# A change to a kernel

A Trainium2 kernel in raw Bass. Each change is traced through the code before it is run; then its result is given, and at the end why.

## The inputs

From the reference program:

~~~python
D_MODEL = 1024
BATCH = 1
SEQ = 512
DEPTH = 2
WIDTH_A = D_MODEL // 2
HEAD_DIM_A = 64
N_HEADS_A = WIDTH_A // HEAD_DIM_A
DILATED_BRANCHES = ((128, 1), (512, 4), (2048, 16))
ROPE_THETA = 10000.0
WIDTH_R = D_MODEL // 4
N_HEADS_R = 4
V_DIM_R = WIDTH_R // N_HEADS_R
QK_DIM_R = V_DIM_R // 2
RET_CHUNK = 128
WIDTH_G = D_MODEL // 4
N_HEADS_G = 4
V_DIM_G = WIDTH_G // N_HEADS_G
QK_DIM_G = V_DIM_G // 2
GLA_LOW_RANK = 16
GLA_TAU = 16.0
GLA_CHUNK = 64
MIX_WIDTH = WIDTH_A + WIDTH_R + WIDTH_G
PROJ_SIZES = (WIDTH_A, WIDTH_A, WIDTH_A,
              N_HEADS_R * QK_DIM_R, N_HEADS_R * QK_DIM_R, WIDTH_R, WIDTH_R,
              N_HEADS_G * QK_DIM_G, N_HEADS_G * QK_DIM_G, WIDTH_G, WIDTH_G, GLA_LOW_RANK)
PROJ_WIDTH = sum(PROJ_SIZES)
D_FF = 128 * ((8 * D_MODEL // 3 + 127) // 128)
CONV_WIDTH = 3
DEEPNORM_ALPHA = (2 * DEPTH) ** 0.25
DEEPNORM_BETA = (8 * DEPTH) ** -0.25
LN_EPS = 1e-5
HEAD_NORM_EPS = 1e-6
A_WIDTH = 512
A_CONV = 3
B_WIDTH = 512
def setup_inputs(seed=0):
    out = dict(first_inputs(seed))
    for name, value in second_inputs(seed + 1).items():
        if name != "x":
            out[name + "_2"] = value
    return out
def setup_inputs(seed=0):
    import zlib
    import numpy as np
    out = dict(_drawn_inputs(seed))
    spreads = {}
    factors = {'b_alpha': 5.006,
     'mix_scale': 3.635,
     'conv_b': 4.278,
     'ab_conv_b_bias_2': 5.798,
     'ab_ln_g_2': 2.968,
     'ab_ln_b_2': 7.905,
     'diff_lam_2': 2.88,
     'diff_norm_g_2': 3.28,
     'moe_br_g_2': 37.185,
     'moe_br_e_2': 21.751}
    for name, (base, spread) in spreads.items():
        noise = np.random.default_rng([zlib.crc32(name.encode()), seed]).standard_normal(out[name].shape)
        drawn = base * np.exp(spread * noise) if base else spread * noise
        out[name] = jnp.asarray(drawn.astype(out[name].dtype))
    for name, factor in factors.items():
        out[name] = (out[name] * factor).astype(out[name].dtype)
    return out
~~~

## The kernel

This version passes the check below. Parts that the changes do not touch are left out, as marked.

~~~python
from contextlib import ExitStack
import numpy as np
import concourse.bass as bass
from concourse import mybir
F32 = mybir.dt.float32
I32 = mybir.dt.int32
BF16 = mybir.dt.bfloat16
F32R = mybir.dt.float32r
ALU = mybir.AluOpType
ACT = mybir.ActivationFunctionType
AX_X = mybir.AxisListType.X
P = 128
SEQ = 512
D = 1024
DEPTH = 2
TT = SEQ // P
KD = D // P
BANK = 512
# ... lines 19 to 29 left out
D_FF = P * ((8 * D // 3 + P - 1) // P)
FT = D_FF // P
# ... lines 32 to 75 left out
class Phase:
    resting = []
    def __init__(self, nc, name):
        self.nc, self.name = nc, name
        self.stack = ExitStack()
        self.sems = []
# ... lines 82 to 85 left out
    def sb(self, name, shape, dt=F32):
        return self.stack.enter_context(self.nc.sbuf_tensor(f"{self.name}_{name}", shape, dt))
# ... lines 88 to 100 left out
class Chain:
    def __init__(self, eng, sem):
        self.eng, self.sem, self.n = eng, sem, 0
# ... lines 104 to 115 left out
class Weights:
    RING = 2
    SLOT = 2048
    def __init__(self, nc, G, name, loads):
        self.nc, self.G, self.loads = nc, G, loads
        sem = lambda n: nc.alloc_semaphore(f"{name}_{n}")
        self.loaded = [sem(f"w_loaded{r}") for r in range(self.RING)]
        self.high = sem("w_high")
        self.split = sem("w_split")
        self.used = sem("w_used")
        self.done = sem("w_done")
        self.sems = self.loaded + [self.high, self.split, self.used, self.done]
        self.issued = 0
    def load(self, eng, upto=None):
        while self.issued < min(upto or len(self.loads), len(self.loads)):
            s = self.issued
            if s >= self.RING:
                eng.wait_ge(self.split, s - self.RING + 1)
            raw = self.G["w_raw"][:, s % self.RING, :]
            for col, n, step, src in self.loads[s]:
                at = col % step
                to = raw[:, col - at:col - at + n * step].rearrange("p (k n) -> p k n", k=n)
                eng.dma_start(to[:, :, at:at + src.shape[2]], src).then_inc(self.loaded[s % self.RING], 16)
            self.issued += 1
# ... lines 140 to 151 left out
        self.nc.gpsimd.tensor_tensor(rounded(self.G["w_low"][:, r, 0:n]), self.G["w_raw"][:, r, 0:n], self.G["w_high"][:, r, 0:n],
                                     ALU.subtract).then_inc(self.split, 1)
# ... lines 154 to 156 left out
        self.nc.vector.tensor_tensor(rounded(self.G["w_low"][:, r, 0:n]), self.G["w_raw"][:, r, 0:n], self.G["w_high"][:, r, 0:n],
                                     ALU.subtract).then_inc(self.split, 1)
# ... lines 159 to 162 left out
    def split_slot(self, dve, s, last_user=None):
# ... lines 164 to 166 left out
        raw, high, low = [self.G[w][:, r, 0:n] for w in ("w_raw", "w_high", "w_low")]
# ... lines 168 to 178 left out
class Split:
    def __init__(self, nc, ph, G, turned, bank):
        self.nc, self.G, self.turned, self.bank = nc, G, turned, bank
        self.high, self.low = ph.sem("high_done"), ph.sem("low_done")
# ... lines 183 to 212 left out
        split = Split(nc, ph, G, transposed, lambda t, j: ps[2 * t + j])
# ... lines 214 to 269 left out
def project_weights(nc, l, G):
    w = lambda r0, r1, c0, c1: G["d"]["w_in"][bass.ds(l, 1), r0:r1, c0:c1].rearrange("o (k p) n -> p (o k) n", p=P)
    slots = []
    for chunk, step in zip(PROJ_CHUNKS, PROJ_STEPS):
        both = [k_slots(w, col, width, step=step) for col, width, _ in chunk]
        for half in range(2):
            at, loads = 0, []
# ... lines 277 to 282 left out
def project_phase(nc, l, G, S, weights):
# ... lines 284 to 296 left out
    SLOTS = 2
# ... lines 298 to 301 left out
    for i, job in enumerate(jobs):
        if job[2] == TM:
            first = SLOTS * job[0] + SLOTS + 1
# ... lines 305 to 325 left out
    with Phase(nc, f"project{l}") as ph:
        ph.sems += weights.sems
        raw = lambda r: S["Y"][:, r % 4, 0:SEQ]
# ... lines 329 to 365 left out
        def _(pe):
            def turn(r):
# ... lines 368 to 374 left out
                nc.tensor.matmul(ps[6 + r % 2][:, :], perm, raw(r), start=True, stop=True).then_inc(rotated, 1)
# ... lines 376 to 407 left out
        def _(act):
            chain = Chain(act, act_step)
            r = 0
            for i, (c, m, kind, col) in enumerate(jobs):
# ... lines 412 to 415 left out
                if kind == ROPE:
# ... lines 417 to 419 left out
                    nc.scalar.copy(raw(r), u[:, :]).then_inc(evacuated, 1)
# ... lines 421 to 442 left out
        def _(pool):
            pool.wait_ge(consts_loaded, 16)
            for r, i in enumerate(ropes):
# ... lines 446 to 449 left out
                nc.gpsimd.tensor_tensor(cosp(r), raw(r), cos, ALU.mult).then_inc(cos_done, 1)
# ... lines 451 to 501 left out
def dilated_phase(nc, l, G, S):
    order = lambda hp: range(TT) if hp % 2 == 0 else reversed(range(TT))
# ... lines 504 to 506 left out
        rows = G["w_raw"][:, :, :].rearrange("p r (j n) -> p (r j) n", n=SEQ)
# ... lines 508 to 618 left out
                nc.vector.tensor_tensor(S["Y"][:, t, 2 * hp * HD_A:2 * (hp + 1) * HD_A].rearrange("p (h e) -> p h e", e=HD_A),
                                        both[:, :, 0:HD_A], inv.to_broadcast([P, 2, HD_A]), ALU.mult).then_inc(out_done, 1)
# ... lines 621 to 651 left out
def mix_phase(nc, l, G, S, next_weights):
# ... lines 653 to 655 left out
    with Phase(nc, f"mix{l}") as ph:
# ... lines 657 to 686 left out
        ps, ident, c, Y = G["ps"], G["ident"], G["c"], S["Y"]
# ... lines 688 to 694 left out
        split = Split(nc, ph, G, turned, turn_bank)
# ... lines 696 to 785 left out
        def _(pool):
            for t in range(TT):
                pool.wait_ge(squared, t + 1)
                nc.gpsimd.tensor_tensor(Y[:, t, 0:512], Y[:, t, 0:512], S["scale"][:, 0:512], ALU.mult).then_inc(scaled, 1)
        @block.vector
        def _(dve):
# ... lines 792 to 820 left out
            def evacuate(t):
                dve.wait_ge(squared, TT + t + 1)
                V.tensor_tensor(Y[:, t, 512:1024], ps[t][:, :], S["gates"][:, t, :], ALU.mult).then_inc(evacuated, 1)
# ... lines 824 to 868 left out
ROW_TILES = Weights.SLOT // D
# ... lines 870 to 873 left out
class RowNorm:
    def __init__(self, nc, ph, G, product_done, rows, rows_loaded, squares, centred):
        self.nc, self.G, self.product_done = nc, G, product_done
        self.g_row, self.b_row = rows
        self.rows_loaded, self.squares, self.centred = rows_loaded, squares, centred
        self.total = ph.sb("total", [P, TT])
        self.less_mean = ph.sb("less_mean", [P, TT])
        self.square_sum = ph.sb("square_sum", [P, TT])
        self.std = ph.sb("std", [P, TT])
        self.rstd = ph.sb("rstd", [P, TT])
        self.summed = ph.sem("summed")
        self.total_done = ph.sem("total_done")
        self.mean_done = ph.sem("mean_done")
        self.squared = ph.sem("squared")
        self.std_done = ph.sem("std_done")
        self.inv_done = ph.sem("inv_done")
        self.centre_done = ph.sem("centre_done")
        self.normed = ph.sem("normed")
# ... lines 892 to 994 left out
        split = Split(nc, ph, G, turned, lambda t, j: ps[2 * t + j])
# ... lines 996 to 1050 left out
def ffn_weights(nc, l, G):
    up = lambda c: G["d"]["w_up"][bass.ds(l, 1), :, c:c + P].rearrange("o (k p) n -> p (o k) n", p=P)
    down = layer_rows(G["d"]["w_down"], l)
    loads = [[(0, KD, P, up(j * P)), (KD * P, KD, P, up(D_FF + j * P))] for j in range(FT)]
# ... lines 1055 to 1061 left out
def ffn_phase(nc, l, G, weights, g_dram, b_dram, next_weights):
    MOD_STEPS = FT - 4
    DOWN_SLOTS = FT // ROW_TILES
# ... lines 1065 to 1070 left out
    with Phase(nc, f"ffn{l}") as ph:
# ... lines 1072 to 1079 left out
        gate = ph.sb("gate", [P, 2, SEQ])
# ... lines 1081 to 1111 left out
        split = Split(nc, ph, G, turned, lambda t, j: ps[2 * t + j])
# ... lines 1113 to 1223 left out
        def _(act):
# ... lines 1225 to 1227 left out
            def silu(j):
# ... lines 1229 to 1231 left out
                nc.scalar.activation(gate[:, j % 2, :], conv[:, (2 * j) % 6, :], ACT.Silu).then_inc(silu_done, 1)
# ... lines 1233 to 1247 left out
            else:
                act.wait_ge(weights.used, DOWN_SLOTS - 1)
# ... lines 1250 to 1325 left out
        def _(pool):
# ... lines 1327 to 1334 left out
            for j in range(FT):
                pool.wait_ge(silu_done, j + 1)
                pool.wait_ge(conv_done, 2 * j + 2)
                nc.gpsimd.tensor_tensor(H[:, j, :], gate[:, j % 2, :], conv[:, (2 * j + 1) % 6, :], ALU.mult).then_inc(glu_done, 1)
                if j in (FT - 3, FT - 2):
                    hidden(j - (FT - 3))
            for s in range(2, DOWN_SLOTS):
# ... lines 1342 to 1346 left out
        at += a.shape[1]
    return found
def acts_room(nc, ctx, G, name):
# ... lines 1350 to 1356 stand in the diff
    weights_room(nc, ctx, G, name)
def first_block(nc, G, parts, project_next):
    d = G["d"]
    for l in range(DEPTH):
        with ExitStack() as ctx:
            sb = lambda name, shape: ctx.enter_context(nc.sbuf_tensor(f"{name}{l}", shape, F32))
            G["consts"] = sb("consts", list(d["consts"].shape))
            G["c"] = views(G["consts"], parts)
            S = {"Y": sb("mixed", [P, TT, D]), "square_sums": sb("square_sums", [P, TT, D // 64]), "scale": sb("mix_scale", [P, D]),
# ... lines 1366 to 1370 left out
            with ExitStack() as wide:
                for n, width in (("QA", SEQ), ("KA", SEQ), ("VA", HEADS_A * VHEAD)):
                    S[n] = wide.enter_context(nc.sbuf_tensor(f"{n}{l}", [P, 4, width], F32))
# ... lines 1374 to 1389 left out
GROUPS, PER_GROUP = 4, 8
EXPERTS = GROUPS * PER_GROUP
# ... lines 1392 to 1394 left out
FIRST_EXPERTS, WIDE, APART = (0, 16), 5, 4
FIRST = len(FIRST_EXPERTS)
# ... lines 1397 to 1451 left out
def norm_mod_phase(nc, name, G, g_dram, shift, scale, following=None, room=None, layer=None):
    with Phase(nc, name) as ph:
# ... lines 1454 to 1472 left out
        split = Split(nc, ph, G, turned, lambda t, j: ps[2 * t + j])
        block = ph.block()
        @block.sync
        def _(sp):
            sp.dma_start(gain[:, :], row_of(g_dram, D)).then_inc(loaded, 16)
            if layer is not None:
                for r, (c0, c1) in enumerate(((D, 2 * D), (0, D), (2 * D, MOD))):
                    sp.dma_start(G["mod"][:, c0:c1], row_of(G["mod_dram"][layer:layer + 1, c0:c1], c1 - c0)).then_inc(mod_loaded[r], 16)
# ... lines 1481 to 1533 left out
def conv_weights(nc, G):
    w = lambda part, m: G["d"]["ab_w_in_2"][0, :, part * A_W + m * P:part * A_W + (m + 1) * P].rearrange("(k p) n -> p k n", p=P)
    out = lambda r0, r1: G["d"]["ab_w_out_2"][0, r0:r1, :].rearrange("(k p) n -> p k n", p=P)
# ... lines 1537 to 1543 stand in the diff
    ROWS = 4 * CONV_B
    PAD_A, PAD_B = CONV_A - 1, CONV_B - 1
    TOKEN_TILES = (1, 2, 0, 3)
# ... lines 1547 to 1551 left out
    with Phase(nc, "conv_mix") as ph:
        ph.sems += weights.sems + stores.stored
# ... lines 1554 to 1608 left out
        norm = NormRoute(nc, ph, G, router, two_rows(ca, 1), two_rows(ca, 1), two_rows(ca, 0),
# ... lines 1610 to 1612 left out
        def _(sp):
            sp.dma_start(ta_rows[:, :], G["d"]["ab_conv_a_2"][0].rearrange("w (m p) -> (w m) p", p=P)).then_inc(rows_loaded, 16)
            sp.dma_start(tb_rows[:, :], G["d"]["ab_conv_b_2"][0].rearrange("w (m p) -> (w m) p", p=P)).then_inc(rows_loaded, 16)
            for v, name in enumerate(("ab_conv_b_bias_2", "ab_ln_g_2", "ab_ln_b_2")):
                sp.dma_start(vec_rows[4 * v:4 * v + 4, :], G["d"][name][0:1, :].rearrange("o (m p) -> (o m) p", p=P)
                             ).then_inc(rows_loaded, 16)
            router.load(sp, norm.w, norm.router_loaded)
            norm.load_vectors(sp)
# ... lines 1621 to 1626 stand in the diff
            nc.gpsimd.memset(ub[:, :, 0:PAD_B], 0.0).then_inc(pads_set, 1)
            nc.gpsimd.memset(pa[:, :, 0:PAD_A], 0.0).then_inc(pads_set, 1)
            nc.gpsimd.memset(mean_w[:, :], 1.0 / A_W).then_inc(pads_set, 1)
# ... lines 1630 to 1772 left out
        def _(dve):
# ... lines 1774 to 1778 left out
            def conv_b(count):
                nonlocal taps_done
                for n in range(taps_done, min(taps_done + count, ALL_TAPS)):
# ... lines 1782 to 1789 left out
                    if m > 0 and w == own_taps(m) - 1:
                        if m == 1:
                            stores.wait(dve)
# ... lines 1793 to 1857 left out
            for t in range(TT):
                for c in range(2):
# ... lines 1860 to 1864 left out
                    V.tensor_tensor(part[:, j % 4, :], ps[j][:, :], gate[:, cols], ALU.mult).then_inc(gated, 1)
# ... lines 1866 to 1871 left out
class Router:
    COLS = GROUPS + EXPERTS
    LOADS = 4
    def __init__(self, nc, ctx, i, G):
        self.i, self.d = i, G["d"]
        self.b = ctx.enter_context(nc.sbuf_tensor(f"router{i}_biases", [P, self.COLS], F32))
        self.logits = G["mod"][:, 0:TT * self.COLS].rearrange("p (t n) -> p t n", t=TT)
        self.rows_stored = nc.alloc_semaphore(f"router{i}_rows_stored")
        self.last_row_stored = nc.alloc_semaphore(f"router{i}_last_row_stored")
    def load(self, sp, w, loaded):
        for name, c0, c1 in (("g", 0, GROUPS), ("e", GROUPS, self.COLS)):
            sp.dma_start(w[:, :, c0:c1], self.d[f"moe_wr_{name}_2"][self.i].rearrange("(k p) n -> p k n", p=P)).then_inc(loaded, 16)
            sp.dma_start(self.b[:, c0:c1], row_of(self.d[f"moe_br_{name}_2"][self.i:self.i + 1, :], c1 - c0)).then_inc(loaded, 16)
class NormRoute:
    VECTORS = 3 * KD
    def __init__(self, nc, ph, G, router, gain, both, squares, rows, features, vector_bank):
        self.nc, self.G, self.router = nc, G, router
        router.last_row = rows(TT - 1)
        self.gain, self.both, self.sq, self.rows, self.features = gain, both, squares, rows, features
        self.vector_bank = G["ps"][vector_bank]
        self.w = ph.sb("router_weights", [P, KD, Router.COLS])
        self.shift_w = ph.sb("router_shift_weights", [P, KD, Router.COLS])
        self.vector_rows = ph.sb("router_vector_rows", [self.VECTORS, P])
        self.vectors = ph.sb("router_vectors", [P, self.VECTORS])
        self.feature_gain = ph.sb("router_feature_gain", [P, KD])
        self.ss = ph.sb("square_sum", [P, TT])
        self.std = ph.sb("row_std", [P, TT])
        self.rstd = ph.sb("row_rstd", [P, TT])
        self.loaded = ph.sem("gain_loaded")
        self.router_loaded = ph.sem("router_loaded")
        self.vectors_loaded = ph.sem("router_vectors_loaded")
        self.vectors_turned = ph.sem("router_vectors_turned")
        self.vectors_copied = ph.sem("router_vectors_copied")
        self.feature_gain_done = ph.sem("router_feature_gain_done")
        self.shift_step = ph.sem("router_shift_step")
        self.w_scaled = ph.sem("router_weights_scaled")
        self.shift_summed = ph.sem("router_shift_summed")
        self.bias_done = ph.sem("router_bias_done")
        self.gain_done = ph.sem("gain_done")
        self.squared = ph.sem("row_squared")
        self.std_done = ph.sem("row_std_done")
        self.inv_done = ph.sem("row_inv_done")
        self.scaled = ph.sem("row_scaled")
        self.shifted = ph.sem("row_shifted")
        self.turned = ph.sem("row_turned")
        self.by_act = ph.sem("features_copied_by_act")
        self.copied = ph.sem("features_copied_by_dve")
        self.routed = ph.sem("routed")
        self.logits_done = ph.sem("logits_done")
    def load_gain(self, sp):
        sp.dma_start(self.gain, row_of(self.G["d"]["norm_g_2"][self.router.i, 1:2, :], D)).then_inc(self.loaded, 16)
# ... lines 1923 to 1926 left out
    def store(self, sp):
        for t in range(TT - 1):
            sp.wait_ge(self.shifted, t + 1)
            sp.dma_start(self.G["h_dram"][t * P:(t + 1) * P, :], self.rows(t)).then_inc(self.router.rows_stored, 16)
# ... lines 1931 to 1937 left out
    def weigh_router(self, pool):
# ... lines 1939 to 1945 left out
        pool.wait_ge(self.router_loaded, 16 * Router.LOADS)
# ... lines 1947 to 1958 left out
    def add_shift(self, dve):
        dve.wait_ge(self.shift_summed, 1)
        b = self.router.b[:, :]
        self.nc.vector.tensor_tensor(b, b, self.vector_bank[:, P:P + Router.COLS], ALU.add).then_inc(self.bias_done, 1)
    def scale_gain(self, dve):
        dve.wait_ge(self.loaded, 16)
        self.nc.vector.scalar_tensor_tensor(self.both, self.G["mod"][:, 4 * D:5 * D], 1.0, self.gain, ALU.add, ALU.mult).then_inc(self.gain_done, 1)
# ... lines 1966 to 1980 left out
    def shift(self, dve, t):
        dve.wait_ge(self.scaled, t + 1)
        self.nc.vector.tensor_tensor(self.rows(t), self.rows(t), self.G["mod"][:, 3 * D:4 * D], ALU.add).then_inc(self.shifted, 1)
# ... lines 1984 to 2010 left out
    def logits(self, dve, t):
# ... lines 2012 to 2015 left out
        self.nc.vector.scalar_tensor_tensor(self.router.logits[:, t, :], self.G["ps"][2 * t][:, 0:Router.COLS],
                                            self.rstd[:, t:t + 1], self.router.b[:, :], ALU.mult, ALU.add).then_inc(self.logits_done, 1)
# ... lines 2018 to 2026 left out
class RouterChain:
    def __init__(self, nc, ph, G, router, ranked_by, early, late):
        self.nc, self.G, self.router = nc, G, router
        N = TOP_E * TT
        room, used = [early, late], [0, 0]
        def place(r, *shape):
            n = int(np.prod(shape))
            flat = room[r][:, used[r]:used[r] + n]
            used[r] += n
            assert used[r] <= room[r].shape[1]
            names = "abc"[:len(shape)]
            return flat.rearrange(f"p ({' '.join(names)}) -> p {' '.join(names)}", **{x: m for x, m in zip(names, shape)})
        now = lambda *shape: place(0, *shape)
        then = lambda *shape: place(1, *shape)
        self.L = router.logits
        self.ptop, self.diff, self.dexp, self.dsum, self.dinv = [now(TT, 1) for _ in range(5)]
        self.oh, self.prod = now(TOP_E, TT, EXPERTS), now(TOP_E, TT * EXPERTS)
        self.fine, self.eq, self.val, self.base, self.past, self.later = [now(TT, EXPERTS) for _ in range(6)]
        self.sums, self.both = ranked_by[:, 0:2 * P], ranked_by[:, 2 * P:].rearrange("p (t e) -> p t e", e=EXPERTS)
        self.gval, self.geq, self.gpen, self.other, self.gexp = [now(TT, GROUPS) for _ in range(5)]
        self.gmax, self.gsum, self.gidx = [now(TT, 1) for _ in range(3)]
        self.top = [now(TT, 1) for _ in range(2)]
        self.idx = [now(TT, 1) for _ in range(2)]
        self.rest, self.n_wide, self.wide_end, self.wide, self.gap_wide, self.second, self.gap, self.n_narrow, self.at_narrow, self.ends_narrow = [now(EXPERTS) for _ in range(10)]
        self.wide_at, self.narrow_at = [now(EXPERTS + 1) for _ in range(2)]
        self.more_wide, self.more = now(EXPERTS, WIDE_OF_ONE), now(EXPERTS, NARROW_OF_ONE)
        self.row, self.half_of, self.local = [now(N, 1) for _ in range(3)]
        self.ends_at = then(WIDE + NARROW, EXPERTS)
        self.wide_ends = then(WIDE, EXPERTS)
        self.reached, self.value, self.hot = then(N, HALVES + 1), then(N, HALVES), then(N, HALF)
        self.empty, self.token, self.place_of = then(HALVES), then(HALVES), then(HALVES)
        self.block_exp, self.wide_exp, self.past_wide, self.pair_used = then(WIDE + NARROW), then(WIDE), then(WIDE), then(FURTHER)
        self.pairs = then(1)
        self.step = ph.sem("router_step")
        self.gmax_done = ph.sem("gmax_done")
        self.gexp_done = ph.sem("gexp_done")
        self.diff_done = ph.sem("diff_done")
        self.dexp_done = ph.sem("dexp_done")
        self.sums_rounded = ph.sem("sums_rounded")
        self.chosen = ph.sem("chosen")
        self.ranked = ph.sem("ranked")
        self.placed = ph.sem("placed")
        self.listed = ph.sem("listed")
        self.slots_ready = ph.sem("slots_ready")
        self.table_set = ph.sem("table_set")
        self.RANK, self.LIST = [G["ps"][b] for b in (4, 5)]
# ... lines 2073 to 2075 left out
        ones, before = rounded(self.sums[:, 0:P]), rounded(self.sums[:, P:2 * P])
# ... lines 2077 to 2099 left out
    def on_vector(self, dve, before_rank):
        nc, G, c2 = self.nc, self.G, self.G["c2"]
        V = nc.vector
        self.chain = Chain(dve, self.step)
# ... lines 2104 to 2107 left out
        rows = lambda a, n: a.rearrange("p (o n) -> p o n", o=1).to_broadcast([P, TT, n])
        over = lambda a, n, m: a.rearrange("p (o n) -> p o n", o=1).to_broadcast([P, m, n])
        each = lambda a, n, m: a.rearrange("p (n o) -> p n o", o=1).to_broadcast([P, n, m])
        order = c2["index_e_less"]
# ... lines 2112 to 2167 left out
        dve.wait_ge(self.router.rows_stored, 16 * (TT - 1))
        dve.wait_ge(self.router.last_row_stored, 16)
# ... lines 2170 to 2203 left out
        V, G, link = self.nc.vector, self.G, self.chain.link
# ... lines 2205 to 2208 left out
        link(V.tensor_tensor(G["gate"][:, 0, :], self.ptop[:, :, 0], self.dinv[:, :, 0], ALU.mult))
        link(V.tensor_tensor(G["gate"][:, 1, :], G["gate"][:, 0, :], self.dexp[:, :, 0], ALU.mult))
        for k in range(TOP_E):
            link(V.tensor_copy(G["y_row"][k][:, :], self.row[:, TT * k:TT * (k + 1), 0]))
class Half:
    def __init__(self, n, row, j=None):
        self.n, self.row, self.j = n, row, j
        self.parity = n % 2
# ... lines 2217 to 2223 left out
class Span:
    def __init__(self, n, j=None):
        self.n, self.j = n, j
        self.parity = n % 2
        k, place = divmod(n - FIRST, APART)
        self.wide = FIRST <= n < FIRST + APART * WIDE and place == 0
        wides = min(max(0, k + (place > 0)), WIDE)
        first = n + wides
        if n < FIRST:
            rows = [n]
        elif self.wide:
            rows = [FIRST + 2 * k, FIRST + 2 * k + 1]
        else:
            rows = [FIRST + 2 * WIDE + n - FIRST - wides]
        self.halves = [Half(first + i, row, j) for i, row in enumerate(rows)]
    def at(self, plus=0):
        return self.n + plus if self.j is None else self.j * 2 + (self.n + plus)
    def loads(self):
        here = 16 * (self.n // 2 + 1)
        return here if self.j is None else self.j * 16 + here
def walk(eng, further, step):
# ... lines 2245 to 2252 left out
        step(FIXED + odd, more, last=(odd == 1))
    step(FIXED + 2, more, end=True)
# ... lines 2255 to 2277 stand in the diff
        part, step = divmod(k, tiles)
        return a[:, part * tiles * P + step:(part + 1) * tiles * P:tiles]
def expert_phase(nc, i, G, weights, router):
    UP, DOWN = UP_SLOTS, DOWN_SLOTS
    with Phase(nc, f"expert{i}") as ph:
        loaded = weights.loaded
        ph.sems += loaded + [router.rows_stored, router.last_row_stored]
# ... lines 2285 to 2291 left out
        late = ph.sb("router_room", [P, 3840])
# ... lines 2293 to 2306 left out
        scattered = [ph.sem(f"scattered{s}") for s in range(2)]
        last_stored = ph.sem("last_stored")
        direct_from = Span(FIXED + 1 - BEHIND).halves[0].n
        assert direct_from % 2 == 0
        rows_zeroed = ph.sem("rows_zeroed")
        ps, ident, d = G["ps"], G["ident"], G["d"]
        chain = RouterChain(nc, ph, G, router, weights.ranked_by, G["mod"][:, TT * Router.COLS:3 * D], late[:, :])
        up_bank = lambda h: ps[h.parity]
        down_bank = lambda h: ps[2 + h.parity]
        rows_bank = lambda h: ps[4 + h.parity]
        hidden_bank = lambda h: ps[6 + h.parity][:, 0:D_EXP // P * HALF]
        block = ph.block()
        def further(eng):
            def read():
                eng.wait_ge(chain.table_set, 1)
# ... lines 2322 to 2324 left out
        def _(sp):
            table = G["block_table"]
            def expert_of(s):
                if s.j is None and s.n < FIRST:
                    return FIRST_EXPERTS[s.n]
                at = slice(s.n, s.n + 1) if s.j is None else bass.ds(s.at(), 1)
                return sp.value_load(table[0:1, at], min_val=0, max_val=EXPERTS - 1)
            def store(s, done=None):
                for h in s.halves:
                    sp.wait_ge(y_done, h.at(1) * 2)
                    sp.dma_start(G["y_dram"][bass.ds(h.first_row(), HALF), :], y[:, h.parity, :]).then_inc(done or stored[h.parity], 16)
            def step(n, j=None, last=False, end=False):
                this, before = Span(n, j), Span(n - 1, j)
                if n == FIRST:
                    sp.wait_ge(chain.table_set, 1)
                to_up = expert_of(this) if n >= 2 and not end else None
                to_down = expert_of(before) if n >= 3 else None
                if to_up is not None:
                    sp.wait_ge(first_used, this.at(-1))
                    for r in range(2):
                        weights.load(sp, r, this.parity, to_up)
                    sp.wait_ge(up_done, before.halves[0].at())
                    for r in range(2, UP):
                        weights.load(sp, r, this.parity, to_up)
                if to_down is not None:
                    sp.wait_ge(down_done, Span(n - 2, j).halves[0].at())
                    for r in range(UP, PLACES):
                        weights.load(sp, r, before.parity, to_down)
# ... lines 2353 to 2363 stand in the diff
                weights.load(sp, r, 0, first)
            sp.wait_ge(router.rows_stored, 16 * (TT - 1))
            sp.wait_ge(router.last_row_stored, 16)
            for r in range(UP, PLACES):
                weights.load(sp, r, 1, second)
# ... lines 2369 to 2373 left out
        def _(pool):
            def gather(n):
                for h in Span(n).halves:
                    if h.n >= 2:
                        pool.wait_ge(rows_turned, h.n - 1)
                    pool.indirect_dma_start(xg[h.parity][:, :], None, G["h_dram"][:, :],
                                            bass.IndirectOffsetOnAxis(ap=G["slot_token"][0:HALF, h.row:h.row + 1], axis=0),
                                            bounds_check=SEQ - 1, oob_is_err=False).then_inc(rows_loaded[h.parity], 16)
            def store(n):
                for h in Span(n).halves:
                    pool.wait_ge(y_done, 2 * (h.n + 1))
                    pool.indirect_dma_start(G["y_dram"][:, :], bass.IndirectOffsetOnAxis(ap=G["slot_row"][0:HALF, h.row:h.row + 1], axis=0),
                                            y[:, h.parity, :], None, bounds_check=BLOCKS * P - 1, oob_is_err=False
                                            ).then_inc(scattered[h.parity], 16)
            pool.wait_ge(router.rows_stored, 16 * (TT - 1))
            pool.wait_ge(router.last_row_stored, 16)
# ... lines 2390 to 2392 left out
            pool.wait_ge(chain.slots_ready, 1)
            for n in range(FIXED + 2):
                if n == FIRST:
                    pool.wait_ge(chain.table_set, 1)
# ... lines 2397 to 2405 left out
        def _(pe):
            def rows_ready(h):
                pe.wait_ge(rows_loaded[h.parity], h.turns(16, 2))
# ... lines 2409 to 2419 left out
            def up_part(s, part, ready, following):
                for w in range(2):
                    pe.wait_ge(loaded[weights.place(s.parity, 2 * part + w)], s.loads())
# ... lines 2423 to 2445 left out
            def down(s, h, following):
# ... lines 2447 to 2449 left out
                for r in range(DOWN):
                    if h.n == s.halves[0].n:
                        pe.wait_ge(loaded[weights.place(s.parity, UP + r)], s.loads())
# ... lines 2453 to 2484 left out
        def _(act):
            def step(n, j=None, last=False, end=False):
                if n >= 1:
                    for h in Span(n - 1, j).halves:
# ... lines 2489 to 2491 left out
                        nc.scalar.copy(hT[:, h.parity, :, :], hidden_bank(h).rearrange("p (k n) -> p k n", k=D_EXP // P)).then_inc(hidden_copied, 1)
                if not end:
                    for h in Span(n, j).halves:
# ... lines 2495 to 2497 left out
                        nc.scalar.activation(sg[:, h.parity, :], up_bank(h)[HALF:P, :], ACT.Silu).then_inc(silu_done, 1)
            chain.on_scalar(act)
            act.wait_ge(router.rows_stored, 16 * (TT - 1))
            act.wait_ge(router.last_row_stored, 16)
            for c in range(2):
                at = slice(HALF * c, HALF * (c + 1))
                nc.scalar.copy(gain[at, :], G["mod"][at, 5 * D + c * BANK:5 * D + (c + 1) * BANK]).then_inc(gain_set, 1)
            walk(act, further(act), step)
        @block.vector
        def _(dve):
            def copy_rows(h):
# ... lines 2509 to 2511 left out
                nc.vector.tensor_copy(xT[:, h.parity, :, :], rows_bank(h)[:, :].rearrange("p (k n) -> p k n", k=KD)).then_inc(x_copied, 1)
            def step(n, j=None, last=False, end=False):
                if not end:
                    for h in Span(n, j).halves:
# ... lines 2516 to 2518 left out
                        nc.vector.tensor_tensor(hid[:, h.parity, :], sg[:, h.parity, :], up_bank(h)[0:HALF, :], ALU.mult).then_inc(hidden_done, 1)
# ... lines 2520 to 2522 left out
                if n >= 1:
                    for h in Span(n - 1, j).halves:
                        dve.wait_ge(down_done, h.at(1))
                        if h.n >= 2:
                            if h.n - 2 < direct_from:
                                dve.wait_ge(scattered[h.parity], h.turns(16))
                            else:
                                dve.wait_ge(stored[h.parity], h.turns(16, -direct_from))
# ... lines 2531 to 2536 left out
            def last_row():
                row = router.last_row
                nc.vector.tensor_tensor(row, row, G["mod"][:, 3 * D:4 * D], ALU.add).then_inc(last_row_done, 1)
# ... lines 2540 to 2544 left out
class Combine:
    def __init__(self, nc, ph, G, rows, squares=None):
        self.nc, self.G, self.rows = nc, G, rows
        self.gathered = [[ph.sem(f"gathered{k}_{t}") for t in range(TT)] for k in range(TOP_E)]
        self.weighted = ph.sem("row_weighted")
        self.summed = ph.sem("rows_summed")
        self.added = ph.sem("rows_added")
        self.squares = ph.sb("squares", [P, D])[:, :] if squares is None else squares
        self.ss = ph.sb("square_sum", [P, TT])
        self.std = ph.sb("std", [P, TT])
        self.rstd = ph.sb("rstd", [P, TT])
        self.squared = ph.sem("squared")
        self.std_done = ph.sem("std_done")
        self.inv_done = ph.sem("inv_done")
# ... lines 2559 to 2563 left out
    def weigh(self, act, t):
        act.wait_ge(self.gathered[0][t], 16)
        self.nc.scalar.mul(self.rows[0][:, t, :], self.rows[0][:, t, :], self.G["gate"][:, 0, t:t + 1]).then_inc(self.weighted, 1)
    def sum(self, dve, t):
# ... lines 2568 to 2570 left out
        self.nc.vector.scalar_tensor_tensor(u, u, self.G["gate"][:, 1, t:t + 1], self.rows[0][:, t, :], ALU.mult, ALU.add).then_inc(self.summed, 1)
# ... lines 2572 to 2582 left out
                                  ).then_inc(self.std_done, 1)
    def scale(self, dve, t, out, gain):
        dve.wait_ge(self.std_done, t + 1)
# ... lines 2586 to 2594 stand in the diff
        self.stored = [nc.alloc_semaphore(f"bias_rows_stored{s}") for s in range(self.OUTS)]
        self.batches = [len(range(s, P // 2 // self.PER, self.OUTS)) for s in range(self.OUTS)]
    def wait(self, eng):
        for s in range(self.OUTS):
            eng.wait_ge(self.stored[s], 32 * self.batches[s])
def bias_norm_phase(nc, G, g_dram, shift, scale, following, layer, stores):
# ... lines 2601 to 2603 left out
    PER, OUTS = stores.PER, stores.OUTS
# ... lines 2605 to 2611 left out
    with Phase(nc, "bias_norm") as ph:
# ... lines 2613 to 2622 left out
        rows = ph.sb("rows", [P, TT, D])
# ... lines 2624 to 2654 left out
        split = Split(nc, ph, G, turned, turn_bank)
# ... lines 2656 to 2663 left out
        def _(sp):
# ... lines 2665 to 2669 left out
            for r, (c0, c1) in enumerate(((D, 2 * D), (0, D), (2 * D, MOD))):
                sp.dma_start(G["mod"][:, c0:c1], row_of(G["mod_dram"][layer:layer + 1, c0:c1], c1 - c0)).then_inc(mod_loaded[r], 16)
# ... lines 2672 to 2797 left out
COL_QC, COL_KC, COL_VC, COL_QI = 0, 512, 1024, 1536
# ... lines 2799 to 2802 left out
ATTN_CHUNKS = [("QC", COL_QC, FM), ("KC", COL_KC, FM), ("VC", COL_VC, TM), ("QD", COL_QD, FM), ("KD", COL_KD, FM),
# ... lines 2804 to 2806 left out
INDEX_COLS = K_AT + KW
def attn_weights(nc, G):
    w = lambda r0, r1, c0, c1: G["d"]["cd_w_in_2"][0, r0:r1, c0:c1].rearrange("(k p) n -> p k n", p=P)
    order = [(COL_VC, BANK), (COL_QI, INDEX_COLS)] + [(col, BANK) for name, col, _ in ATTN_CHUNKS if name != "VC"]
# ... lines 2811 to 2819 left out
def attn_project_phase(nc, G, S, weights, room, g_dram, layer):
# ... lines 2821 to 2828 left out
    SLOTS = 2
# ... lines 2830 to 2835 left out
    mod = lambda n: G["mod"][:, n * D:(n + 1) * D]
    shift, scale = mod(0), mod(1)
    with Phase(nc, "attn_project") as ph:
# ... lines 2839 to 2852 left out
        rows = room[0]
        first_root = ph.sb("first_root", [P, 1])
        turn_bank = lambda t, j: G["ps"][4 + (2 * t + j) % 4]
        split = Split(nc, ph, G, turned, turn_bank)
# ... lines 2857 to 3038 left out
        def _(dve):
# ... lines 3040 to 3074 left out
            place = lambda t: score[:, t % 2, :] if t < TT - 1 else S["score"][:, :]
# ... lines 3076 to 3096 left out
class ChosenBias:
    RING = 3
    def __init__(self, nc, ctx, G):
        self.G = G
        self.units = [(hp, t) for hp in range(HEADS_C // 2) for t in range(TT - 1)] + [(hp, TT - 1) for hp in range(HEADS_C // 2)]
        self.rows = ctx.enter_context(nc.sbuf_tensor("chosen_bias", [P, self.RING, 2, SEQ], F32))
        self.loaded = [nc.alloc_semaphore(f"chosen_bias_loaded{r}") for r in range(self.RING)]
        self.issued = 0
    def load_bias(self, sp, upto):
        while self.issued < upto:
            i = self.issued
            hp, t = self.units[i]
            for m in range(2):
                sp.dma_start(self.rows[:, i % self.RING, m, :], self.G["bias_dram"][(2 * hp + m) * TT + t, :, :]
                             ).then_inc(self.loaded[i % self.RING], 16)
# ... lines 3112 to 3167 left out
                    nc.tensor.matmul(score_bank(i, m)[:, :], S["QC"][r:r + HD_C, hp, t * P:(t + 1) * P], S["KC"][r:r + HD_C, hp, :],
                                     start=True, stop=False)
# ... lines 3170 to 3225 left out
                nc.vector.tensor_tensor(S["Y"][:, t, 2 * hp * HD_C:2 * (hp + 1) * HD_C].rearrange("p (h e) -> p h e", e=HD_C),
                                        both[:, :, 0:HD_C], inv.to_broadcast([P, 2, HD_C]), ALU.mult).then_inc(out_done, 1)
# ... lines 3228 to 3271 left out
def differential_phase(nc, G, S, following):
# ... lines 3273 to 3275 left out
    with Phase(nc, "differential") as ph:
# ... lines 3277 to 3279 left out
        second = ph.sb("second_part", [P, 2, SEQ])
# ... lines 3281 to 3326 left out
        def _(pool):
            def scale_second(u):
# ... lines 3329 to 3331 left out
                nc.gpsimd.tensor_scalar(second[:, u % 2, :], PR[:, u % 4, 1, :], coef[:, u:u + 1], None, ALU.mult).then_inc(second_done, 1)
# ... lines 3333 to 3414 left out
        def _(act):
# ... lines 3416 to 3438 left out
                if u >= 4:
                    take(u - 4)
            for u in range(N - 4, N):
# ... lines 3442 to 3448 stand in the diff
        out_done = ph.sem("out_done")
        gated = ph.sem("gated_done")
        added = ph.sem("added")
        ps, X, XH, XL = G["ps"], G["X"], G["XH"], G["XL"]
        slots = len(weights.loads)
        split = Split(nc, ph, G, turned, lambda t, j: ps[2 * t + j])
        part, rows, features, gains = room
        norm = NormRoute(nc, ph, G, router, gains[:, 0:D], gains[:, D:2 * D], Y[:, 0, :], lambda t: rows[t],
                         lambda j: features[:, j, :, :], 7)
        block = ph.block()
        @block.sync
        def _(sp):
            norm.load_vectors(sp)
# ... lines 3462 to 3467 stand in the diff
            norm.weigh_router(pool)
        @block.tensor
        def _(pe):
            for t in range(TT):
                for j in range(2):
# ... lines 3473 to 3475 left out
                    for n in range(4):
                        k = 4 * j + n
                        last = nc.tensor.transpose(ps[2 * t + j][:, n * P:(n + 1) * P], Y[:, t, k * P:(k + 1) * P], G["ident"])
# ... lines 3479 to 3530 left out
        def _(dve):
# ... lines 3532 to 3538 left out
            for t in range(TT):
                for c in range(2):
# ... lines 3541 to 3545 left out
                    V.tensor_tensor(part[:, j % 4, :], ps[j][:, :], gate[:, cols], ALU.mult).then_inc(gated, 1)
# ... lines 3547 to 3554 left out
        rows = [ph.sb(f"y_rows{k}", [P, TT, D]) for k in range(TOP_E)]
# ... lines 3556 to 3598 left out
def second_block(nc, G):
    d = G["d"]
    mod = lambda n: G["mod"][:, n * D:(n + 1) * D]
    rows_of = lambda w: (lambda r0, r1: w[0, r0:r1, :].rearrange("(k p) n -> p k n", p=P))
    routers = [Router(nc, G["second"], i, G) for i in range(DEPTH)]
    with ExitStack() as ctx:
        parts_room(nc, ctx, G, "conv")
# ... lines 3606 to 3613 stand in the diff
        room = sb("attn_room", [P, len(names), 4, SEQ])
        S = {n: room[:, j, :, :] for j, n in enumerate(names)}
        S["VC"] = sb("attn_values", [P, 4, HEADS_C * VHEAD])
# ... lines 3617 to 3619 left out
        with ExitStack() as parts:
            parts_room(nc, parts, G, "attn")
            w_in = attn_weights(nc, G)
            rows = lambda j: room[:, j:j + 2, :, :].rearrange("p j m n -> p (j m n)").rearrange("p (t n) -> p t n", t=TT)
            attn_project_phase(nc, G, S, w_in, (rows(0), rows(2)), d["norm_g_2"][1, 0:1, :], 1)
        S["Y"] = sb("attn_mixed", [P, TT, D])
        S["ident"] = sb("attn_ident", [P, P])
        S["head_gain"], S["head_squares"] = sb("head_gain", [P, 2 * HD_D]), sb("head_squares", [P, len(HEAD_UNITS)])
        chosen_bias = ChosenBias(nc, ctx, G)
        differential_phase(nc, G, S, chosen_bias)
        weights_room(nc, ctx, G, "attn_out")
        w_out = row_weights(nc, "attn_out", rows_of(d["cd_w_out_2"]), KD, G)
        chosen_attention_phase(nc, G, S, chosen_bias, w_out)
        with ExitStack() as parts:
# ... lines 3634 to 3641 stand in the diff
        G = {"d": d}
        G["ps"] = [ctx.enter_context(nc.psum_tensor(f"bank{i}", [P, BANK], F32)) for i in range(8)]
        sb = lambda name, shape, dt=F32: ctx.enter_context(nc.sbuf_tensor(name, shape, dt))
        G["X"] = sb("x_tokens", [P, TT, D])
        G["ident"] = sb("ident", [P, P])[:, :]
        G["ones_col"] = sb("ones_col", [P, 1])
        G["cond"] = sb("cond", [P, KD])
        G["mod_dram"] = nc.dram_tensor("modulation_rows", [DEPTH, MOD], F32).ap()
# ... lines 3650 to 3655 stand in the diff
            load_phase(nc, G, project_first)
            first_block(nc, G, parts, project_first)
        G["consts2"] = sb("consts2", list(d["consts2"].shape))
        G["c2"] = views(G["consts2"], parts2)
        G["mod"] = sb("modulation", [P, 6 * D])
        G["slot_token"] = sb("slot_token", [P, HALVES], I32)
        G["slot_row"] = sb("slot_row", [P, HALVES], I32)
        G["gate"] = sb("gate", [P, TOP_E, TT])
# ... lines 3664 to 3667 left out
        G["second"] = ctx
        second_block(nc, G)
_INS = ["x", "w_in", "w_alpha", "b_alpha", "mix_scale", "w_out", "ln1_g", "ln1_b", "w_up", "conv_w", "conv_b", "w_down",
# ... lines 3671 to 3695 left out
~~~

## The check

Each version is built for the chip and then run in the instruction-level simulator with its race detector on. The run must end, and the outputs must be finite and agree with the reference within bounds. A version can fail by a data race, a semaphore race, a deadlock, NaN or inf, wrong values, a read of memory that it has not written, or a refusal by the build. The simulator fills memory that was never written with NaN and refuses most reads of bytes that still belong to an earlier tile.

## Change 1, to the kernel above

~~~diff
--- before.py
+++ after.py
@@ -1350,7 +1350,7 @@
     for n in ("XH", "XL"):
         G[n] = ctx.enter_context(nc.sbuf_tensor(f"{name}_{n}", [P, KD, SEQ], F32))
 def weights_room(nc, ctx, G, name):
-    for n in ("w_raw", "w_high", "w_low"):
+    for n in ("w_high", "w_low"):
         G[n] = ctx.enter_context(nc.sbuf_tensor(f"{name}_{n}", [P, Weights.RING, Weights.SLOT], F32))
 def parts_room(nc, ctx, G, name):
     acts_room(nc, ctx, G, name)
@@ -1537,7 +1537,7 @@
     loads = [[(0, KD, P, w(*CONV_JOBS[i])), (KD * P, KD, P, w(*CONV_JOBS[i + 1]))] for i in range(0, len(CONV_JOBS), 2)]
     loads += [[(0, ROW_TILES, D, out(k * P, (k + ROW_TILES) * P))] for k in range(0, KD, ROW_TILES)]
     return Weights(nc, G, "conv_mix", loads)
-def conv_mix_phase(nc, G, weights, gate, router, stores):
+def conv_mix_phase(nc, G, weights, gate, router, stores, experts):
     jobs = CONV_JOBS
     IN_SLOTS = len(jobs) // 2
     BANKS = 6
@@ -1621,6 +1621,8 @@
             weights.load(sp)
             sp.wait_ge(ya_low, 4)
             norm.load_gain(sp)
+            sp.wait_ge(weights.split, len(weights.loads))
+            experts.load_early(sp)
             norm.store(sp)
         @block.gpsimd
         def _(pool):
@@ -2255,23 +2257,32 @@
     return more
 UP_SLOTS, DOWN_SLOTS = 4, 2
 PLACES = UP_SLOTS + DOWN_SLOTS
+EARLY = Weights.RING
 KU = KD // 2
 KDN = D_EXP // P // DOWN_SLOTS
 class ExpertWeights:
-    def __init__(self, nc, ctx, i, G):
+    def __init__(self, nc, i, G):
         self.i, self.d = i, G["d"]
-        self.ranked_by = ctx.enter_context(nc.sbuf_tensor(f"expert{i}_ranked_by", [P, 2 * P + TT * EXPERTS], F32))
-        self.raw = ctx.enter_context(nc.sbuf_tensor(f"expert{i}_w_raw", [P, 2 * PLACES, Weights.SLOT], F32))
+        self.early = G["w_raw"]
         self.loaded = [nc.alloc_semaphore(f"expert{i}_w_loaded{r}") for r in range(2 * PLACES)]
+    def allocate(self, nc, ctx):
+        self.ranked_by = ctx.enter_context(nc.sbuf_tensor(f"expert{self.i}_ranked_by", [P, 2 * P + TT * EXPERTS], F32))
+        self.late = ctx.enter_context(nc.sbuf_tensor(f"expert{self.i}_w_late", [P, 2 * PLACES - EARLY, Weights.SLOT], F32))
+    def load_early(self, sp):
+        for r in range(EARLY):
+            self.load(sp, r, 0, FIRST_EXPERTS[0])
+    def room(self, parity, r):
+        n = self.place(parity, r)
+        return self.early[:, n, :] if n < EARLY else self.late[:, n - EARLY, :]
     def place(self, parity, r):
         return UP_SLOTS * parity + r if r < UP_SLOTS else 2 * UP_SLOTS + DOWN_SLOTS * parity + r - UP_SLOTS
     def view(self, parity, r):
-        return self.raw[:, self.place(parity, r), :].rearrange("p (k n) -> p k n", k=KU if r < UP_SLOTS else KDN)
+        return self.room(parity, r).rearrange("p (k n) -> p k n", k=KU if r < UP_SLOTS else KDN)
     def load(self, sp, r, parity, e):
         name, part = (("moe_w_gate_2", 0), ("moe_w_up_2", 0), ("moe_w_gate_2", 1), ("moe_w_up_2", 1), ("moe_w_down_2", 0), ("moe_w_down_2", 1))[r]
         tiles = KU if r < UP_SLOTS else KDN
         k0 = part * tiles * P
-        sp.dma_start(self.raw[:, self.place(parity, r), :],
+        sp.dma_start(self.room(parity, r),
                      self.d[name][self.i, bass.ds(e, 1), k0:k0 + tiles * P, :].rearrange("o (p k) n -> p (o k n)", p=P)
                      ).then_inc(self.loaded[self.place(parity, r)], 16)
     def features(self, a, k, tiles):
@@ -2353,11 +2364,10 @@
                 if j is not None:
                     store(Span(n - 3, j))
             first, second = FIRST_EXPERTS
-            for r in range(3):
+            for r in range(EARLY, UP):
                 weights.load(sp, r, 0, first)
             sp.wait_ge(last_row_done, 1)
             sp.dma_start(G["h_dram"][SEQ - P:SEQ, :], router.last_row).then_inc(router.last_row_stored, 16)
-            weights.load(sp, 3, 0, first)
             for r in range(UP):
                 weights.load(sp, r, 1, second)
             for r in range(UP, PLACES):
@@ -2586,9 +2596,10 @@
         self.nc.vector.reciprocal(self.rstd[:, t:t + 1], self.std[:, t:t + 1]).then_inc(self.inv_done, 1)
         dve.wait_ge(self.inv_done, t + 1)
         return self.nc.vector.scalar_tensor_tensor(out, self.G["X"][:, t, :], self.rstd[:, t:t + 1], gain, ALU.mult, ALU.mult)
-def moe(nc, i, G, router):
+def moe(nc, i, G, router, weights):
     with ExitStack() as stream:
-        expert_phase(nc, i, G, ExpertWeights(nc, stream, i, G), router)
+        weights.allocate(nc, stream)
+        expert_phase(nc, i, G, weights, router)
 class BiasStores:
     PER, OUTS = 4, 3
     def __init__(self, nc):
@@ -3442,7 +3453,7 @@
                 if u >= N - 3:
                     copy(u)
                 take(u)
-def attn_out_phase(nc, G, Y, weights, gate, room, router):
+def attn_out_phase(nc, G, Y, weights, gate, room, router, experts):
     with Phase(nc, "attn_out") as ph:
         ph.sems += weights.sems
         turned = ph.sem("turned")
@@ -3462,6 +3473,8 @@
             norm.load_gain(sp)
             router.load(sp, norm.w, norm.router_loaded)
             weights.load(sp)
+            sp.wait_ge(weights.split, len(weights.loads))
+            experts.load_early(sp)
             norm.store(sp)
         @block.gpsimd
         def _(pool):
@@ -3606,8 +3619,9 @@
         w_in = conv_weights(nc, G)
         stores = BiasStores(nc)
         bias_norm_phase(nc, G, d["norm_g_2"][0, 0:1, :], mod(0), mod(1), w_in, 0, stores)
-        conv_mix_phase(nc, G, w_in, mod(2), routers[0], stores)
-    moe(nc, 0, G, routers[0])
+        experts = ExpertWeights(nc, 0, G)
+        conv_mix_phase(nc, G, w_in, mod(2), routers[0], stores, experts)
+    moe(nc, 0, G, routers[0], experts)
     with ExitStack() as ctx:
         sb = lambda name, shape: ctx.enter_context(nc.sbuf_tensor(name, shape, F32))
         names = ("QC", "KC", "QD", "KD", "VD")
@@ -3634,8 +3648,10 @@
             G["XH"], G["XL"] = parts.enter_context(nc.sbuf_tensor("attn_out_XH", [P, KD, SEQ], F32)), masks
             rows = [chosen_bias.rows[:, r, :, :].rearrange("p m n -> p (m n)") for r in range(TT - 1)]
             rows = [S["Y"][:, TT - 1, :]] + rows
-            attn_out_phase(nc, G, S["Y"], w_out, mod(2), (S["QC"], rows, room[:, 3:5, :, :], S["VC"].rearrange("p m n -> p (m n)")), routers[1])
-    moe(nc, 1, G, routers[1])
+            experts = ExpertWeights(nc, 1, G)
+            attn_out_phase(nc, G, S["Y"], w_out, mod(2), (S["QC"], rows, room[:, 3:5, :, :], S["VC"].rearrange("p m n -> p (m n)")), routers[1],
+                           experts)
+    moe(nc, 1, G, routers[1], experts)
     combine_final_phase(nc, G)
 def build(nc, d, parts, parts2):
     with ExitStack() as ctx:
@@ -3650,6 +3666,7 @@
         G["eps_ln"] = sb("eps_ln", [P, 1])
         G["eps_norm"] = sb("eps_norm", [P, 1])
         G["y_dram"] = nc.dram_tensor("y_rows", [BLOCKS * P, D], F32).ap()
+        G["w_raw"] = sb("w_raw", [P, Weights.RING, Weights.SLOT])
         with ExitStack() as first:
             parts_room(nc, first, G, "first")
             project_first = project_weights(nc, 0, G)
~~~

### Trace

1. Hunks in order.
- `weights_room` no longer allocates `w_raw`; `build` allocates one `w_raw` [128, 2, 2048] fp32 (16384 bytes per partition) for the whole kernel.
- `conv_mix_phase` gains `experts`; SP adds `wait_ge(weights.split, len(weights.loads))` and `load_early` before `norm.store`.
- `EARLY = 2`; `ExpertWeights` splits into `early` (`w_raw`) and `late` (10 slots); `room` picks between them; `ranked_by` and `late` are allocated in `allocate`; the `loaded` semaphores are allocated in `__init__`.
- Expert SP prologue: loads r = 2, 3 of parity 0 before `last_row_done`; the later load of r = 3 goes.
- `moe` takes `weights` and calls `allocate`.
- `attn_out_phase` gets the same wait and `load_early`.
- `second_block` builds `ExpertWeights` before `conv_mix_phase` and before `attn_out_phase`.

2. Slot map. `place(0, r)` for r = 0..3 is 0..3, `place(1, r)` is 4..7, down slots are 8, 9 and 10, 11. n = 0, 1 go to `early[:, n, :]`, n = 2..11 to `late[:, 0..9, :]`, which has 12 − 2 = 10 slots. `view` and `load` both use `room`, so reader and writer agree. `load_early` reaches only n < 2, so `self.late` is never touched before `allocate`. The DMA is fp32 SBUF from DRAM on SP, the same form as before.

3. Load counts. Parity 0, expert 0: r = 0, 1 in the earlier phase, r = 2, 3 in `range(EARLY, UP)`, r = 4, 5 in the `range(UP, PLACES)` loop. Each place gets one load, so each `loaded` reaches 16. PE waits `s.loads()`: n = 0 gives 16, n = 2 gives 32, n = 4 gives 48. Places 0, 1 reach 16 from the early load and 32 from step 2. The removed lines carry no wait. Counts match.

4. Do the early increments survive the phase end? `loaded` comes from `nc.alloc_semaphore`, and only `expert_phase` adds it to a phase: `ph.sems += loaded + [router.rows_stored, router.last_row_stored]`. `conv_mix` lists `weights.sems + stores.stored`, `attn_out` lists `weights.sems`. `router.rows_stored` is incremented in `norm.store` of those phases and awaited in `expert_phase` at `16 * (TT - 1)`; that wait is met only if such a semaphore keeps its value across the boundary, so `loaded` keeps its 16 too. The exit code of `Phase` is left out.

5. Semaphore number. The 12 semaphores are now live during `conv_mix` and `attn_out`. The Trainium skill, Trainium Architecture, gives 256 per core. The phase lists are partly left out, so no total can be formed; `NormRoute` has 21 and `Weights` 6. The content of `Phase.resting` is left out as well.

6. Does the early DMA overwrite `w_raw` while a split still reads it? The low split reads `w_raw[:, r, 0:n]` and carries `.then_inc(self.split, 1)`, on Pool or on DVE. The existing ring rule is `wait_ge(self.split, s - self.RING + 1)`: load s = 2 waits for 1, s = 3 for 2, so `split` ≥ k stands for slots 0..k−1 consumed. With L loads the new wait at L equals the rule for s = L + 1, the maximum value, met only when every split has incremented. In `attn_out`, KD = 8 and `ROW_TILES` = 2 suggest L = 4, wait 4; `row_weights` is left out. The high split also reads raw, and the low split reads `w_high`, so it follows it. The write is ordered by the wait at the full count.

7. Is `split` ever L? A last slot that skips the increment would hang SP. Both printed low splits increment; the tail of `split_slot` (lines 168 to 178) is left out. No printed line omits the increment.

8. Cycle through SP? The new wait sits before `norm.store`, whose results (`rows_stored`) are awaited only in `expert_phase`. In `conv_mix`, `load_gain` is issued before the wait, so `scale_gain` is not held. In `attn_out`, `load_vectors`, `load_gain`, `router.load` and `weights.load` all precede it. Nothing the splits need lies behind the wait, so SP gets through.

9. Is `w_raw` used for something else late in these phases? In `conv_mix` the `NormRoute` arguments printed use `ca`; the `rows` and `features` arguments stand in lines 1610 to 1612, left out. In `attn_out` the room is `S["QC"]`, `chosen_bias.rows`, `S["Y"]`, `room[:, 3:5]` and `S["VC"]`, none of them `w_raw`. `router.last_row` there is `rows[3]`, a `chosen_bias` row. The one printed borrowing of `w_raw` is in `dilated_phase`, long before.

10. Freed memory under the in-flight DMA? The early DMA may land after the phase closes. Its target belongs to the `build` context and is not freed, so `late` and `ranked_by` cannot overlap it. The first PE read follows `pe.wait_ge(loaded[weights.place(s.parity, 2 * part + w)], s.loads())` at 16, one DMA per semaphore; the Trainium skill, DMA, states that the full 16 means all data landed.

11. Reload in the expert phase. At n = 2, r = 0, 1 of parity 0 wait `first_used` ≥ `this.at(-1)` = 1; the same at n = 4 with 3, and in the dynamic spans. These waits are unchanged and guard places 0, 1 wherever they live.

12. Next user of `w_raw` after expert 0. The attention weights now load into the same bytes. `w_in = attn_weights(nc, G)` is built after `moe(nc, 0, ...)`, and its object is passed only to `attn_project_phase`, so its loads fall after the expert phase has closed. Every expert load into places 0, 1 is awaited by PE in its span, and `end` steps load nothing upward (`not end`). Prefetches between ordinary phases (`following`, `next_weights`) already shared one `w_raw` within a room; across rooms, `w_in` of `conv` and `w_out` are created after the previous room's last phase.

13. Space. In the first block, `conv`, `attn_project` and `attn_out`, `w_raw` was already live: the total is unchanged. In `expert_phase`, 12 slots of 8192 bytes become 10 plus 2: unchanged. It grows by 16384 bytes in `differential_phase` and `combine_final_phase`. `differential` runs before `weights_room(nc, ctx, G, "attn_out")`, which used to add 49152 bytes on top, so it has 32768 fewer persistent bytes than `chosen_attention_phase`; its local tensors are left out. The final phase holds two 16384-byte row tensors with no expert room, far below the expert peak. The moved allocation shifts addresses, but all stay multiples of 4.

14. Weighing. No printed line yields a certain fault. Open points, by likelihood: SBUF room in `differential_phase`, a hidden use of `w_raw` in the `conv_mix` norm arguments, and semaphore handling at the phase exit. The riskiest new access is the early DMA into `w_raw`, closed by `sp.wait_ge(weights.split, len(weights.loads))` before it and by the PE wait on `loaded` after it. The forecast is a pass.

Verdict before the run: it passes the check (chance of passing: 77 in 100).

### Result

The version passed the check. It also gave the right result on a Trainium2 chip.

## Why change 1 passed

A near version read memory that it had not written, or went out of bounds:

~~~text
RuntimeError: Attempt to read data for sbuf tensor expert0_w_raw (id: 189) accessed memory that's potentially conflicting with
  - conv_w_raw (line 1354, 
~~~

From that version to this one (the hunks that bear on the fault; 4 others are left out):

~~~diff
--- before.py
+++ after.py
@@ -1351,5 +1351,5 @@
         G[n] = ctx.enter_context(nc.sbuf_tensor(f"{name}_{n}", [P, KD, SEQ], F32))
 def weights_room(nc, ctx, G, name):
-    for n in ("w_raw", "w_high", "w_low"):
+    for n in ("w_high", "w_low"):
         G[n] = ctx.enter_context(nc.sbuf_tensor(f"{name}_{n}", [P, Weights.RING, Weights.SLOT], F32))
 def parts_room(nc, ctx, G, name):
@@ -1623,6 +1623,5 @@
             norm.load_gain(sp)
             sp.wait_ge(weights.split, len(weights.loads))
-            for n in range(Weights.RING):
-                experts.load_early(sp, n, G["w_raw"][:, n, :])
+            experts.load_early(sp)
             norm.store(sp)
         @block.gpsimd
@@ -2259,25 +2258,30 @@
 UP_SLOTS, DOWN_SLOTS = 4, 2
 PLACES = UP_SLOTS + DOWN_SLOTS
+EARLY = Weights.RING
 KU = KD // 2
 KDN = D_EXP // P // DOWN_SLOTS
 class ExpertWeights:
-    EARLY = ([4, 5], [1, 2])
     def __init__(self, nc, i, G):
         self.i, self.d = i, G["d"]
+        self.early = G["w_raw"]
         self.loaded = [nc.alloc_semaphore(f"expert{i}_w_loaded{r}") for r in range(2 * PLACES)]
-        self.order = self.EARLY[i] + [r for r in range(2 * PLACES) if r not in self.EARLY[i]]
     def allocate(self, nc, ctx):
-        self.raw = ctx.enter_context(nc.sbuf_tensor(f"expert{self.i}_w_raw", [P, 2 * PLACES, Weights.SLOT], F32))
+        self.ranked_by = ctx.enter_context(nc.sbuf_tensor(f"expert{self.i}_ranked_by", [P, 2 * P + TT * EXPERTS], F32))
+        self.late = ctx.enter_context(nc.sbuf_tensor(f"expert{self.i}_w_late", [P, 2 * PLACES - EARLY, Weights.SLOT], F32))
+    def load_early(self, sp):
+        for r in range(EARLY):
+            self.load(sp, r, 0, FIRST_EXPERTS[0])
+    def room(self, parity, r):
+        n = self.place(parity, r)
+        return self.early[:, n, :] if n < EARLY else self.late[:, n - EARLY, :]
     def place(self, parity, r):
-        return self.order[UP_SLOTS * parity + r if r < UP_SLOTS else 2 * UP_SLOTS + DOWN_SLOTS * parity + r - UP_SLOTS]
-    def load_early(self, sp, n, room):
-        self.load(sp, n % UP_SLOTS, n // UP_SLOTS, FIRST_EXPERTS[n // UP_SLOTS], room)
+        return UP_SLOTS * parity + r if r < UP_SLOTS else 2 * UP_SLOTS + DOWN_SLOTS * parity + r - UP_SLOTS
     def view(self, parity, r):
-        return self.raw[:, self.place(parity, r), :].rearrange("p (k n) -> p k n", k=KU if r < UP_SLOTS else KDN)
-    def load(self, sp, r, parity, e, room=None):
+        return self.room(parity, r).rearrange("p (k n) -> p k n", k=KU if r < UP_SLOTS else KDN)
+    def load(self, sp, r, parity, e):
         name, part = (("moe_w_gate_2", 0), ("moe_w_up_2", 0), ("moe_w_gate_2", 1), ("moe_w_up_2", 1), ("moe_w_down_2", 0), ("moe_w_down_2", 1))[r]
         tiles = KU if r < UP_SLOTS else KDN
         k0 = part * tiles * P
-        sp.dma_start(self.raw[:, self.place(parity, r), :] if room is None else room,
+        sp.dma_start(self.room(parity, r),
                      self.d[name][self.i, bass.ds(e, 1), k0:k0 + tiles * P, :].rearrange("o (p k) n -> p (o k n)", p=P)
                      ).then_inc(self.loaded[self.place(parity, r)], 16)
@@ -2362,11 +2365,10 @@
                     store(Span(n - 3, j))
             first, second = FIRST_EXPERTS
-            soon = [(r, parity) for parity in range(2) for r in range(UP)][len(weights.EARLY[i]):]
-            for r, parity in soon[:2]:
-                weights.load(sp, r, parity, FIRST_EXPERTS[parity])
+            for r in range(EARLY, UP):
+                weights.load(sp, r, 0, first)
             sp.wait_ge(last_row_done, 1)
             sp.dma_start(G["h_dram"][SEQ - P:SEQ, :], router.last_row).then_inc(router.last_row_stored, 16)
-            for r, parity in soon[2:]:
-                weights.load(sp, r, parity, FIRST_EXPERTS[parity])
+            for r in range(UP):
+                weights.load(sp, r, 1, second)
             for r in range(UP, PLACES):
                 weights.load(sp, r, 0, first)
@@ -3665,4 +3667,5 @@
         G["eps_norm"] = sb("eps_norm", [P, 1])
         G["y_dram"] = nc.dram_tensor("y_rows", [BLOCKS * P, D], F32).ap()
+        G["w_raw"] = sb("w_raw", [P, Weights.RING, Weights.SLOT])
         with ExitStack() as first:
             parts_room(nc, first, G, "first")
~~~

The most fragile place is the hand-over of the two early weight slots from `conv_mix_phase` to `expert_phase`. `load_early` writes through `room(parity, r)`, which for n < `EARLY` is `self.early[:, n, :]`, and `view` reads through the same `room`. `self.early` is `G["w_raw"]`, now allocated in `build` for the whole kernel, so writer and reader name one tensor that is never freed in between. `sp.wait_ge(weights.split, len(weights.loads))` holds the DMA behind the last split, and PE waits `loaded` at `s.loads()` = 16.

The near version kept `w_raw` in `weights_room`, wrote the early weights into `G["w_raw"][:, n, :]`, that is `conv_w_raw`, let the room close, and read them through `view` as `self.raw`, the newly allocated `expert0_w_raw`. Its `EARLY` table of [4, 5] likely aimed those slots at the old addresses. The prologue skipped them (`[len(weights.EARLY[i]):]`), so nothing wrote them under the new name before the read. The rule comes from the check and the message: most reads of bytes that still belong to an earlier tensor are refused, and the message names `expert0_w_raw` against `conv_w_raw`. The message does not name the reading instruction; likely the first up matmul. The near version on a chip: not run.

The trace in hindsight. The forecast was right. Steps 2 and 10 decided it: `view` and `load` share `room`, and the target lives in the `build` context. Steps 4, 5, 7, 9 and 13 rested on left-out lines (the `Phase` exit, phase semaphore lists, the tail of `split_slot`, the `conv_mix` norm arguments, `differential` locals); step 6 inferred L = 4 without `row_weights`. The result settles the open doubts: SBUF room sufficed, the semaphores fitted, `split` reached its full count, `loaded` kept its 16 across the phase end, and no other use of `w_raw` collided in the run.

To carry over. When a load is moved into an earlier phase, check that it writes the same tensor, by name, that the later phase reads, and that this tensor is allocated in a scope spanning both phases. Then check that the DMA is ordered behind the buffer's last previous reader, as it is here by the wait for the full count.
